# A change to a kernel

A Trainium2 kernel in Tile for eight cores. Each change is traced through the code before it is run; then its result is given, and at the end why.

## The inputs

From the reference program:

~~~python
D_MODEL = 1024
BATCH = 1
SEQ = 256
DEPTH = 4
GRID_W = 64
CTX_LEN = 256
N_MIXERS = 3
N_CONV_LAYERS = (DEPTH + 2) // 3
N_SSM_LAYERS = (DEPTH + 1) // 3
N_ATTN_LAYERS = DEPTH // 3
DEEPNORM_ALPHA = (2 * DEPTH) ** 0.25
DEEPNORM_BETA = (8 * DEPTH) ** -0.25
LN_EPS = 1e-5
RMS_EPS = 1e-6
CONV_WIDTH = 31
SSM_D_INNER = 2 * D_MODEL
SSM_HEAD_DIM = 64
SSM_HEADS = SSM_D_INNER // SSM_HEAD_DIM
SSM_GROUPS = 8
SSM_HPG = SSM_HEADS // SSM_GROUPS
SSM_STATE = 128
SSM_CONV_WIDTH = 5
SSM_CHUNK = 128
SSM_BC = SSM_GROUPS * SSM_STATE
SSM_XBC = SSM_D_INNER + 2 * SSM_BC
SSM_IN = SSM_D_INNER + SSM_XBC + 2 * SSM_HEADS
ATTN_HEAD_DIM = 64
ATTN_HEADS = D_MODEL // ATTN_HEAD_DIM
ATTN_KV_HEADS = 4
ATTN_Q_PER_KV = ATTN_HEADS // ATTN_KV_HEADS
ATTN_QKV = (ATTN_HEADS + 2 * ATTN_KV_HEADS) * ATTN_HEAD_DIM
ATTN_BLOCK = 128
ROPE_THETA = 10000.0
FFN_HIDDEN = -(-8 * D_MODEL // (3 * 256)) * 256
F32 = jnp.float32
kernel_name = "hybrid_conv_ssd_gqa_diffusion_trunk"
~~~

## The kernel

This version passes the check below. Parts that the changes do not touch are left out, as marked.

~~~python
import numpy as np
import ml_dtypes
from concourse import mybir, bass
BF = mybir.dt.bfloat16
F32 = mybir.dt.float32
HF = mybir.dt.float16
ACT = mybir.ActivationFunctionType
OP = mybir.AluOpType
AX = mybir.AxisListType
G = [list(range(8))]
ALL = ("core_a", "core_b", "hbm")
ALPHA = 8.0 ** 0.25
LN_EPS = 1e-5
RMS_EPS = 1e-6
FT = (128, 128, 96)
def input_shard_spec():
    return {
        "x": (None, ALL, None),
        "ctx": (None, ALL, None),
        "ada_w": (None, None, ALL),
        "ada_b": (None, ALL),
        "ffn_w1": (None, None, ALL),
# ... lines 23 to 33 left out
def kernel(tc, ins, outs):
    nc = tc.nc
    V, S, P, T, D = nc.vector, nc.scalar, nc.gpsimd, nc.tensor, nc.sync
# ... lines 37 to 39 left out
    with tc.sbuf_pool(name="const", bufs=1) as cp, tc.sbuf_pool(name="wt", bufs=1) as wp, \
            tc.sbuf_pool(name="xch", bufs=1) as xp, tc.sbuf_pool(name="work", bufs=1) as kp, \
            tc.sbuf_pool(name="ada", bufs=3) as ap_, \
            tc.psum_pool(name="mm", bufs=5) as pm, tc.psum_pool(name="sm", bufs=3) as psm:
        def mm(dt=F32, n=512, p=128):
            return pm.tile([p, n], dt, name="mmps", tag="mm")
        def sm(dt=F32, n=512, p=128):
            return psm.tile([p, n], dt, name="smps", tag="sm")
        def cst(arr, name, dt=BF, eng=D):
            arr = np.ascontiguousarray(arr)
            a = arr.astype(ml_dtypes.bfloat16) if dt == BF else arr.astype(np.float32)
            h = nc.inline_tensor(a, name="c_" + name)
            t = cp.tile(list(a.shape), dt, name=name)
            eng.dma_start(out=t[:], in_=h[:])
            return t
        eye = np.eye(128)
        tri = np.triu(np.ones((128, 128)))
        blk = np.zeros((128, 128))
        blk[0:64, 0:64] = blk[64:, 64:] = 1.0 / 64
        dsel = np.zeros((128, 256))
        for hd in range(4):
            dsel[hd, (hd // 2) * 128 + 64 * (hd % 2):(hd // 2) * 128 + 64 * (hd % 2) + 64] = 1.0
        isel = np.zeros((128, 16))
        for r in range(8):
            for q in (0, 32, 64):
                isel[q + r, r] = 1.0
                isel[q + r, 8 + r] = -1.0
        ident = cst(eye, "ident", eng=S)
        idh = cp.tile([128, 128], HF, name="idh")
        V.tensor_copy(idh[:], ident[:])
        def rows_T(name, parts, n, eng=D, zero=False):
            st = kp.tile([128, 128], BF, name=name + "_r", tag="rowsT", bufs=4)
            if zero:
                V.memset(st[:], 0.0)
            for r0, cnt, src, *cs in parts:
                dst = st[r0:r0 + cnt, cs[0]:cs[1]] if cs else st[r0:r0 + cnt, :]
                if len(cs) > 2:
                    dst = dst.rearrange("o (d f) -> o d f", d=2)
                eng.dma_start(out=dst, in_=src)
            ps = sm(BF)
            T.transpose(ps[:, 0:n], st[0:n, :], ident[0:n, 0:n])
            t = cp.tile([128, n], F32, name=name)
            V.tensor_copy(t[:], ps[:, 0:n])
            return t
        cT = rows_T("cT", [
            (0, 8, ins["c_ctx"][:].rearrange("(k p) -> k p", p=128)),
            (8, 8, ins["c"][0, :].rearrange("(k p) -> k p", p=128)),
            (16, 24, ins["ada_b"][:, :].rearrange("l (j p) -> (l j) p", p=128)),
        ], 40)
        chain = []
        def big(out, in_):
            ins_ = D.dma_start(out=out, in_=in_).ins
            if len(chain) >= 2:
                tc.add_manual_dep(ins_, chain[-2].name, mybir.DependencyInfo(mybir.DependencyClass.Sync, mybir.DependencyReason.DATA),
                                  reason="short queue")
            chain.append(ins_)
        adaw = {}
        def load_ada(i):
            src = ins["ada_w"][i].rearrange("(k p) c -> p k c", p=128)
            for hf in range(2):
                t = ap_.tile([128, 8, 384], BF, name="adaw", tag="adaw")
                big(out=t[:], in_=src[:, :, hf * 384:(hf + 1) * 384])
                adaw[i, hf] = t
        pw1, pw2, w1, w3, w2 = {}, {}, {}, {}, {}
        def load_conv(j):
            t = wp.tile([128, 8, 256], BF, name=f"pw1_{j}", tag="pw1")
            src = ins["conv_pw1_w"][j].rearrange("(k p) c -> p k c", p=128)
            big(out=t[:, :, 0:128], in_=src[:, :, ds(pid * 128, 128)])
            big(out=t[:, :, 128:256], in_=src[:, :, ds(pid * 128 + 1024, 128)])
            pw1[j] = t
            t = wp.tile([128, 8, 128], BF, name=f"pw2_{j}", tag="pw2")
            big(out=t[:], in_=ins["conv_pw2_w"][j].rearrange("(k p) c -> p k c", p=128))
            pw2[j] = t
        def load_ffn(i):
            for d, nm in ((w1, "ffn_w1"), (w3, "ffn_w3")):
                t = wp.tile([128, 8, 352], BF, name=f"{nm}_{i}", tag=nm, bufs=2)
                big(out=t[:], in_=ins[nm][i].rearrange("(k p) c -> p k c", p=128))
                d[i] = t
            t = wp.tile([128, 3, 1024], BF, name=f"w2_{i}", tag="w2", bufs=2)
            src = ins["ffn_w2"][i]
            big(out=t[:, 0:2, :], in_=src[0:256, :].rearrange("(k p) c -> p k c", p=128))
            big(out=t[0:96, 2, :], in_=src[256:352, :])
            w2[i] = t
        hcur = {}
        X0 = {}
        for s, nm in ((0, "ctx"), (1, "x")):
            xr = kp.tile([32, 1024], BF, name="xr", tag=f"zs{s}")
            S.dma_start(out=xr[:], in_=ins[nm][0, :, :])
            ps = sm(BF)
            for k in range(8):
                T.transpose(ps[:, k * 32:(k + 1) * 32], xr[:, k * 128:(k + 1) * 128], ident[0:32, 0:32])
            xb = kp.tile([128, 256], BF, name=f"xb{s}", tag=f"y2{s}")
            V.tensor_copy(xb[:], ps[:, 0:256])
            h = kp.tile([128, 8, 32], F32, name=f"h{s}", tag=f"h{s}", bufs=2)
            V.tensor_copy(h[:].rearrange("p a b -> p (a b)"), ps[:, 0:256])
            hcur[s] = h
            t = xp.tile([128, 8, 256], BF, name=f"X{s}", tag=f"aa_R{s}")
            with tc.collective(replica_groups=G, shared_outs=[t[:]], sems=1, stream=s) as cc:
                inc = cc.remote_dma_broadcast_einops(t[:], xb[:], remote_sem=cc.sems[0], repeat="R p f -> S p R f")
                cc.wait_inc(cc.sems[0], inc, acquire=[t[:]])
            X0[s] = t
        load_ada(0)
        cA = cst(np.concatenate([np.full((128, 128), 1.0 / 1024), np.where(tri > 0, 0.0, -1e30), np.where(tri.T > 0, 0.0, -1e30),
                                 np.full((128, 128), 1.0 / 256), blk, dsel, isel], axis=1), "cA", eng=S)
        ones_ln, nmf, nmb = cA[:, 0:128], cA[:, 128:256], cA[:, 256:384]
        ones256, ones64, dsel, isel = cA[:, 384:512], cA[:, 512:640], cA[:, 640:896], cA[0:72, 896:912]
        load_conv(0)
        dww = rows_T("dww", [
            (0, 62, ins["conv_dw_w"][:, :, :].rearrange("l t c -> (l t) c")),
            (62, 2, ins["conv_dw_b"][:, :]),
            (64, 2, ins["conv_pw2_b"][:, :]),
            (66, 2, ins["conv_pw1_b"][:, ds(pid * 128, 128)]),
            (68, 2, ins["conv_pw1_b"][:, ds(pid * 128 + 1024, 128)]),
        ], 70, eng=S)
        lnv = rows_T("lnv", [
            (0, 32, ins["ln_mix_g"][:, :].rearrange("l (k p) -> (l k) p", p=128)),
            (32, 32, ins["ln_mix_b"][:, :].rearrange("l (k p) -> (l k) p", p=128)),
            (64, 32, ins["ln_ffn_g"][:, :].rearrange("l (k p) -> (l k) p", p=128)),
            (96, 32, ins["ln_ffn_b"][:, :].rearrange("l (k p) -> (l k) p", p=128)),
        ], 128, eng=S)
        eye8 = nc.inline_tensor(np.eye(8, dtype=np.float32), name="c_eye8")
        sel8 = cp.tile([128, 8], F32, name="sel8")
        S.dma_start(out=sel8[:], in_=eye8[ds(pid, 1), :].broadcast_to([128, 8]))
        scw = ins["ssm_conv_w"][0]
        scb = ins["ssm_conv_b"][0]
        sv_parts = [
            (0, 16, ins["conv_norm_g"][:, :].rearrange("l (k p) -> (l k) p", p=128)),
            (16, 16, ins["conv_norm_b"][:, :].rearrange("l (k p) -> (l k) p", p=128)),
        ]
        sv_parts += [
            (32, 5, scw[:, ds(pid * 256, 128)]), (37, 5, scw[:, ds(pid * 256 + 128, 128)]),
            (42, 5, scw[:, ds(pid * 128 + 2048, 128)]), (47, 5, scw[:, ds(pid * 128 + 3072, 128)]),
            (52, 2, scb[ds(pid * 256, 256)].rearrange("(k p) -> k p", p=128)),
# ... lines 173 to 176 left out
        ]
        for r0, nm in ((58, "ssm_a_log"), (59, "ssm_dt_bias")):
            sv_parts.append((r0, 1, ins[nm][0:1, :].rearrange("o (d f) -> o d f", d=2)[:, :, ds(pid * 4, 4)], 0, 8, 2))
        for r0, nm in ((61, "attn_q_norm"), (62, "attn_k_norm")):
            sv_parts.append((r0, 1, ins[nm][0:1, :].unsqueeze(1).broadcast_to([1, 2, 64]), 0, 128, 2))
        sv = rows_T("sv", sv_parts, 63, eng=P, zero=True)
        alog, dtbf, qkg = sv[0:8, 58:59], sv[0:8, 59:60], sv[:, 61:63]
        dcb = cp.tile([4, 1], BF, name="dcb")
        V.tensor_copy(dcb[:], sv[0:4, 60:61])
        ps = sm()
        for t_ in range(2):
            T.matmul(ps[:, t_:t_ + 1], lhsT=dsel[0:4, t_ * 128:t_ * 128 + 128], rhs=dcb[:], start=True, stop=True)
        dcol = cp.tile([128, 2], F32, name="dcol")
        V.tensor_copy(dcol[:], ps[:, 0:2])
        aneg = cp.tile([8, 1], F32, name="aneg")
        S.activation(aneg[:], alog, ACT.Exp)
        V.tensor_scalar(aneg[:], aneg[:], -1.0, None, OP.mult)
        load_ada(1)
        load_ffn(0)
        wz = wp.tile([128, 8, 768], BF, name="wz", tag="wz")
        wdt = wp.tile([128, 8, 8], BF, name="wdt")
        wo_s = wp.tile([128, 2, 1024], BF, name="wo_s")
# ... lines 199 to 202 left out
        big(out=wz[:, :, 640:768], in_=src[:, :, ds(pid * 128 + 5120, 128)])
        big(out=wdt[:, :, 0:4], in_=src[:, :, ds(pid * 4 + 6144, 4)])
        big(out=wdt[:, :, 4:8], in_=src[:, :, ds(pid * 4 + 6176, 4)])
        sgn = cst(np.stack([np.repeat([1.0, -1.0], 4), np.repeat([0.0, 1.0], 4)], axis=1), "sgn", F32, eng=S)
        I8 = cst(np.eye(8), "I8", F32, eng=S)
        big(out=wo_s[:], in_=ins["ssm_out_w"][0].rearrange("(k p) c -> p k c", p=128))
        load_ada(2)
        load_ffn(1)
        wq = wp.tile([128, 8, 320], BF, name="wq")
        src = ins["attn_qkv_w"][0].rearrange("(k p) c -> p k c", p=128)
        kvh = pid // 2
# ... lines 214 to 216 left out
        big(out=wq[:, :, 256:320], in_=src[:, :, ds(kvh * 64 + 1280, 64)])
        pr = np.zeros((128, 128))
        for i in range(64):
            pr[2 * i + 1, 2 * i] = -1.0
            pr[2 * i, 2 * i + 1] = 1.0
        tok = np.arange(256)
        inv = (10000.0 ** (-np.arange(0, 32, 2, dtype=np.float32) / 32)).astype(np.float32)
        ang = np.concatenate([(tok // 64)[:, None] * inv, (tok % 64)[:, None] * inv], axis=1).astype(np.float32)
        ang = np.repeat(ang, 2, axis=1).T
        cF = cst(np.concatenate([pr, np.tile(np.cos(ang), (2, 1)), np.tile(np.sin(ang), (2, 1))], axis=1), "cF", F32)
        prot, cosT, sinT = cF[:, 0:128], cF[:, 128:384], cF[:, 384:640]
        wo_a = wp.tile([128, 8, 128], BF, name="wo_a")
        big(out=wo_a[:], in_=ins["attn_out_w"][0].rearrange("(k p) c -> p k c", p=128))
        load_ada(3)
        load_ffn(2)
        load_conv(1)
        load_ffn(3)
        eps_rms = cp.tile([128, 1], F32, name="eps_rms")
        V.memset(eps_rms[:], RMS_EPS)
        eps_ln = cp.tile([128, 1], F32, name="eps_ln")
        V.memset(eps_ln[:], LN_EPS)
        one_c = cp.tile([128, 1], F32, name="one_c")
        V.memset(one_c[:], 1.0)
        def bc(dst, src_, pat, mode, stream):
            with tc.collective(replica_groups=G, shared_outs=[dst[:]], sems=1, stream=stream) as cc:
                (recv,) = cc.sems
                inc = cc.remote_dma_broadcast_einops(dst[:], src_[:], remote_sem=recv, **{mode: pat})
                cc.wait_inc(recv, inc, acquire=[dst[:]])
        def allgather(src_, shape, dt, tag, stream):
            dst = xp.tile([shape[0], 8] + shape[1:], dt, name="ag_" + tag, tag="ag_" + tag)
            d2 = dst if len(shape) == 2 else None
            bc(dst, src_, "R p f -> S p R f", "repeat", stream)
            return dst
        def a2a(src_, f, tag, stream):
            dst = xp.tile([128, 8, f], HF, name="aa_" + tag, tag="aa_" + tag)
            bc(dst, src_, "R p S f -> S p R f", "rearrange", stream)
            return dst
        lng = {("m", i): (lnv[:, 8 * i:8 * i + 8], lnv[:, 32 + 8 * i:40 + 8 * i]) for i in range(4)}
        lng.update({("f", i): (lnv[:, 64 + 8 * i:72 + 8 * i], lnv[:, 96 + 8 * i:104 + 8 * i]) for i in range(4)})
        silc = cp.tile([128, 8, 2], HF, name="silc")
        for s in range(2):
            S.activation(silc[:, :, s], cT[:, 8 * s:8 * s + 8], ACT.Silu)
        M, GB, nonlocal_sc = {}, {}, {}
        def ada(i):
            ps = sm()
            for j in range(6):
                for k in range(8):
                    T.matmul(ps[:, 2 * j:2 * j + 2], lhsT=adaw[i, j // 3][:, k, (j % 3) * 128:(j % 3 + 1) * 128],
                             rhs=silc[:, k, :], start=(k == 0), stop=(k == 7))
            mine = cp.tile([128, 12], F32, name=f"adm{i}")
            V.tensor_tensor(mine[:].rearrange("p (j s) -> p j s", s=2), ps[:, 0:12].rearrange("p (j s) -> p j s", s=2),
                            cT[:, 16 + 6 * i:22 + 6 * i].unsqueeze(2).broadcast_to([128, 6, 2]), OP.add)
            m = cp.tile([128, 8, 12], F32, name=f"mod{i}")
            bc(m, mine, "R p f -> S p R f", "repeat", "ada")
            M[i] = m[:].rearrange("p r (j s) -> p (r j) s", s=2)
            prep(i)
        def mq(i, q, s):
            return M[i][:, q * 8:(q + 1) * 8, s]
        def prep(i):
            nonlocal_sc[i] = sc = cp.tile([128, 96], F32, name=f"sc{i}")
            V.tensor_scalar(sc[:], M[i].rearrange("p a s -> p (a s)"), 1.0, None, OP.add)
            for q, key in ((0, ("f", i - 1)), (3, ("m", i))):
                if key[1] < 0:
                    continue
                g, b = lng[key]
                t = cp.tile([128, 2, 16], F32, name=f"gb{q}{i}")
                scq = sc[:, q * 16 + 16:q * 16 + 32].rearrange("p (c s) -> p c s", s=2)
                tg, tb_ = (t[:, z, :].rearrange("p (c s) -> p c s", s=2) for z in range(2))
                V.tensor_tensor(tg, scq, g.unsqueeze(2).broadcast_to([128, 8, 2]), OP.mult)
                V.tensor_tensor(tb_, scq, b.unsqueeze(2).broadcast_to([128, 8, 2]), OP.mult)
                V.tensor_tensor(tb_, tb_, M[i][:, q * 8:q * 8 + 8, :], OP.add)
                GB[key] = (tg, tb_)
        def gown(key, i, s):
            t = cp.tile([128, 8], F32, name="go_" + key)
            o = cp.tile([128, 1], F32, name="gr_" + key)
            V.tensor_tensor(t[:], mq(i, 2, s), sel8[:], OP.mult)
            V.tensor_reduce(o[:], t[:], AX.X, OP.add)
            return o
        def bt(ap):
            return ap.unsqueeze(2).broadcast_to([128, 8, 32])
        def bk(ap):
            return ap.unsqueeze(1).broadcast_to([128, 8, 32])
        scr = cp.tile([128, 1], F32, name="scr")
        def table(f):
            S.activation(scr[:], one_c[:], f)
        def stats(r16, r, s):
            sq = kp.tile([128, 8, 32], BF, name="st", tag=f"st{s}")
            S.activation(sq[:], r16[:], ACT.Square)
            ps = sm()
            for k in range(8):
                T.matmul(ps[:, 0:32], lhsT=ones_ln, rhs=r16[:, k, :], start=(k == 0), stop=(k == 7))
            for k in range(8):
                T.matmul(ps[:, 32:64], lhsT=ones_ln, rhs=sq[:, k, :], start=(k == 0), stop=(k == 7))
            var = kp.tile([128, 32], F32, name="var", tag=f"var{s}")
            m2 = kp.tile([128, 32], F32, name="m2", tag=f"m2{s}")
            d = kp.tile([128, 8, 32], F32, name="d", tag=f"d{s}")
            S.activation(m2[:], ps[:, 0:32], ACT.Square)
            V.tensor_tensor(d[:], r[:], bk(ps[:, 0:32]), OP.subtract)
            V.tensor_tensor(var[:], ps[:, 32:64], m2[:], OP.subtract)
            V.tensor_scalar(var[:], var[:], 0.0, None, OP.max)
            S.activation(var[:], var[:], ACT.Ln, bias=eps_ln[:])
            S.activation(var[:], var[:], ACT.Exp, scale=-0.5)
            return d, var
        def post(s, y, lg, GBt, last=False):
            hf = hcur[s][:].rearrange("p a b -> p (a b)")
            r16 = kp.tile([128, 8, 32], HF, name="r16", tag=f"r16{s}")
            r = kp.tile([128, 8, 32], F32, name="r", tag=f"r{s}")
            V.scalar_tensor_tensor(r16[:].rearrange("p a b -> p (a b)"), hf, ALPHA, y, OP.mult, OP.add)
            V.scalar_tensor_tensor(r[:].rearrange("p a b -> p (a b)"), hf, ALPHA, y, OP.mult, OP.add)
            d, rstd = stats(r16, r, s)
            table(ACT.Silu)
            g, b = lng[lg]
            if last:
                h = kp.tile([128, 8, 32], BF, name="hb", tag="hb")
                V.tensor_tensor(r[:], d[:], bt(g), OP.mult)
                V.tensor_tensor(r[:], r[:], bk(rstd[:]), OP.mult)
                V.tensor_tensor(h[:], r[:], bt(b), OP.add)
                return h
            u = kp.tile([128, 8, 32], HF, name="u", tag=f"u{s}", bufs=2)
            V.tensor_tensor(r[:], d[:], bt(GBt[0]), OP.mult)
            V.tensor_tensor(r[:], r[:], bk(rstd[:]), OP.mult)
            V.tensor_tensor(u[:], r[:], bt(GBt[1]), OP.add)
            U = ag_u(u, s)
            h = kp.tile([128, 8, 32], F32, name=f"h{s}", tag=f"h{s}", bufs=2)
            V.tensor_tensor(d[:], d[:], bk(rstd[:]), OP.mult)
            V.tensor_tensor(d[:], d[:], bt(g), OP.mult)
            V.tensor_tensor(h[:], d[:], bt(b), OP.add)
            hcur[s] = h
            return U
        def ag_u(u, s):
            dst = xp.tile([128, 8, 256], HF, name=f"U{s}", tag=f"U{s}")
            bc(dst, u[:].rearrange("p a b -> p (a b)"), "R p f -> S p R f", "repeat", s)
            return dst
        def rhs_k(U, k):
            return U[:, :, k * 32:(k + 1) * 32]
        def v3(ap):
            return ap.rearrange("p (a b) -> p a b", b=32)
        def reduce_rs(R):
            ps = mm()
            for c in range(8):
                T.matmul(ps[:, 0:256], lhsT=idh[:], rhs=R[:, c, :], start=(c == 0), stop=(c == 7))
            return ps[:, 0:256]
        def rowpar(s, ktiles, gate):
            Y = xp.tile([128, 8, 8, 32], HF, name=f"Y{s}", tag=f"Y{s}")
            for c in range(8):
                ps = mm()
                n = len(ktiles)
                for q, (lf, rh) in enumerate(ktiles):
                    T.matmul(ps[:, 0:256], lhsT=lf(c), rhs=rh, start=(q == 0), stop=(q == n - 1))
                if c % 2:
                    S.activation(Y[:, :, c, :], v3(ps[:, 0:256]), ACT.Copy, scale=gate[:, c:c + 1])
                else:
                    V.tensor_scalar(Y[:, :, c, :], v3(ps[:, 0:256]), gate[:, c:c + 1], None, OP.mult)
            return a2a(Y[:].rearrange("p s c t -> p s (c t)"), 256, f"R{s}", s)
        def gate_tile(key, i, q, s):
            return mq(i, q, s)
        def ffn(s, i, U):
            hid = kp.tile([128, 3, 256], HF, name="hid", tag=f"hid{s}")
            for m in range(3):
                n = FT[m]
                p1, p3 = mm(), mm()
                for w, p in ((w1[i], p1), (w3[i], p3)):
                    for k in range(8):
# ... lines 380 to 383 left out
                sl = kp.tile([128, 256], HF, name="sl", tag=f"sl{s}", bufs=2)
                S.activation(sl[0:n, :], p1[0:n, 0:256], ACT.Silu)
                V.tensor_tensor(hid[0:n, m, :], sl[0:n, :], p3[0:n, 0:256], OP.mult)
            kt = [(lambda c, m=m: w2[i][0:FT[m], m, c * 128:(c + 1) * 128], hid[0:FT[m], m, :]) for m in range(3)]
            R = rowpar(s, kt, gate_tile(f"f{i}{s}", i, 5, s))
            yield
            table(ACT.Ln)
            return reduce_rs(R)
        diag = {}
        def build_diag(j):
            t = wp.tile([128, 31, 128], BF, name="diag", tag="diag")
            for tp in range(31):
                V.tensor_scalar(t[:, tp, :], ident[:], dww[:, j * 31 + tp:j * 31 + tp + 1], 0.5, OP.mult, OP.mult)
            diag[j] = t
        def conv(s, i, U):
            j = i // 3
            pg, pa = mm(), mm()
            for o, p in ((128, pg), (0, pa)):
                for k in range(8):
                    T.matmul(v3(p[:, 0:256]), lhsT=pw1[j][:, k, o:o + 128], rhs=rhs_k(U, k), start=(k == 0), stop=(k == 7))
            hb = kp.tile([128, 1], F32, name="hbias", tag=f"hbias{s}")
            V.tensor_scalar(hb[:], dww[:, 68 + j:69 + j], 0.5, None, OP.mult)
            th = kp.tile([128, 256], F32, name="th", tag=f"th{s}")
            S.activation(th[:], pg[:, 0:256], ACT.Tanh, bias=hb[:], scale=0.5)
            av = kp.tile([128, 256], F32, name="av", tag=f"av{s}")
            V.tensor_scalar(av[:], pa[:, 0:256], dww[:, 66 + j:67 + j], None, OP.add)
            vp = kp.tile([128, 286], HF, name="vp", tag=f"vp{s}")
            V.memset(vp[:, 0:15], 0.0)
            V.memset(vp[:, 271:286], 0.0)
            V.scalar_tensor_tensor(vp[:, 15:271], th[:], 1.0, av[:], OP.add, OP.mult)
            yield
            pc = mm()
            for tp in range(31):
                T.matmul(pc[:, 0:256], lhsT=diag[j][:, tp, :], rhs=vp[:, tp:tp + 256], start=(tp == 0), stop=(tp == 30))
            y1 = kp.tile([128, 8, 32], HF, name="y1", tag=f"y1{s}")
            V.tensor_scalar(y1[:].rearrange("p a b -> p (a b)"), pc[:, 0:256], dww[:, 62 + j:63 + j], None, OP.add)
            R1 = a2a(y1[:], 32, f"R1{s}", s)
            yield
            table(ACT.Ln)
            d, rstd = stats(R1, R1, s)
            table(ACT.Silu)
            V.tensor_tensor(d[:], d[:], bt(sv[:, 8 * j:8 * j + 8]), OP.mult)
            V.tensor_tensor(d[:], d[:], bk(rstd[:]), OP.mult)
            V.tensor_tensor(d[:], d[:], bt(sv[:, 16 + 8 * j:24 + 8 * j]), OP.add)
            wn = kp.tile([128, 8, 32], HF, name="wn", tag=f"wn{s}")
            S.activation(wn[:], d[:], ACT.Silu)
            W = ag_u(wn, s)
            yield
            po = mm()
            for k in range(8):
                T.matmul(v3(po[:, 0:256]), lhsT=pw2[j][:, k, :], rhs=rhs_k(W, k), start=(k == 0), stop=(k == 7))
            go = gown(f"{i}{s}", i, s)
            y2 = kp.tile([128, 8, 32], HF, name="y2", tag=f"y2{s}")
            V.tensor_scalar(y2[:].rearrange("p a b -> p (a b)"), po[:, 0:256], dww[:, 64 + j:65 + j], go[:], OP.add, OP.mult)
            R2 = a2a(y2[:], 32, f"R2{s}", s)
            yield
            table(ACT.Ln)
            return R2[:].rearrange("p a b -> p (a b)")
        sdiag = wp.tile([128, 20, 128], BF, name="sdiag")
        cum3s = []
        for s in range(2):
            t = cp.tile([72, 256], BF, name=f"cum3{s}")
# ... lines 446 to 448 left out
        def ssm(s, U):
            zs = kp.tile([128, 2, 256], HF, name="zs", tag=f"zs{s}")
            xp_ = kp.tile([128, 4, 260], HF, name="xpad", tag=f"xpad{s}")
            V.memset(xp_[:, :, 0:2], 0.0)
            V.memset(xp_[:, :, 258:260], 0.0)
            pd = mm()
            for k in range(8):
                T.matmul(v3(pd[0:8, 0:256]), lhsT=wdt[:, k, :], rhs=rhs_k(U, k), start=(k == 0), stop=(k == 7))
# ... lines 457 to 467 left out
            xbc = kp.tile([128, 4, 256], HF, name="xbc", tag=f"xbc{s}")
# ... lines 469 to 474 left out
            dt = kp.tile([8, 256], F32, name="dt", tag=f"th{s}")
            e = kp.tile([8, 256], F32, name="dte", tag=f"av{s}")
# ... lines 477 to 481 left out
            dta = kp.tile([8, 256], F32, name="dta", tag=f"d{s}")
            V.tensor_scalar(dta[:], dt[:], aneg[:], None, OP.mult)
            cum = kp.tile([8, 256], F32, name="cum", tag=f"r{s}")
            V.tensor_tensor_scan(cum[:], dta[:], dta[:], 0.0, OP.add, OP.bypass)
            ce = kp.tile([8, 2], F32, name="ce", tag=f"ce{s}")
# ... lines 487 to 495 left out
            tk = kp.tile([128, 2, 2, 8], F32, name="tk", tag=f"tk{s}")
# ... lines 497 to 508 left out
            xt = kp.tile([128, 2, 256], HF, name="xt", tag=f"xt{s}")
# ... lines 510 to 514 left out
            xd = kp.tile([128, 2, 2, 256], HF, name="xd", tag=f"xd{s}")
# ... lines 516 to 519 left out
            cb = kp.tile([128, 2, 384], BF, name="cb", tag=f"cb{s}")
# ... lines 521 to 527 left out
            if s == 0:
                btk = kp.tile([128, 2, 128], HF, name="btk", tag="btk")
# ... lines 530 to 533 left out
                for dr in range(2):
                    xw = kp.tile([128, 2, 256], HF, name="xw", tag="cs", bufs=2)
# ... lines 536 to 541 left out
                    hT = cp.tile([128, 256], HF, name=f"hT{dr}")
# ... lines 543 to 545 left out
            g2 = kp.tile([128, 2, 256], F32, name="g2", tag=f"g2{s}")
            sq = kp.tile([128, 2, 256], BF, name="sq", tag=f"sq{s}")
            def expand(hd):
# ... lines 549 to 551 left out
                for dr in range(2):
# ... lines 553 to 565 left out
                    L = kp.tile([128, 384], HF, name="L", tag="L", bufs=2)
                    S.activation(L[:], pe[:, 0:384], ACT.Exp)
                    mt = kp.tile([128, 384], BF, name="mt", tag="mt", bufs=4)
# ... lines 569 to 571 left out
                if s == 1:
                    ec = kp.tile([128, 2, 256], HF, name="ec", tag="ec", bufs=2)
                    S.activation(ec[:].rearrange("p a b -> p (a b)"), pc[:], ACT.Exp)
                    cs = kp.tile([128, 2, 256], HF, name="cs", tag="cs", bufs=2)
# ... lines 576 to 580 left out
            for hd in range(5):
                mats = expand(hd) if hd < 4 else None
                if pend is not None:
# ... lines 584 to 587 left out
                    for q, (lh, rh, i0, n) in enumerate(pend):
                        T.matmul(py[rows, i0:i0 + n], lhsT=lh, rhs=rh, start=(q == 0), stop=(q == len(pend) - 1),
                                 skip_group_check=True)
                    if h0 % 2 == 1:
                        t_ = h0 // 2
                        V.scalar_tensor_tensor(g2[:, t_, :], xbc[:, t_, :], dcol[:, t_:t_ + 1], py[:, 0:256], OP.mult, OP.add)
                        V.tensor_tensor(g2[:, t_, :], g2[:, t_, :], zs[:, t_, :], OP.mult)
                        S.activation(sq[:, t_, :], g2[:, t_, :], ACT.Square)
                pend = mats
                if hd in (1, 2):
                    yield
            yield
            pr_ = mm()
            for t_ in range(2):
                T.matmul(pr_[:, 0:256], lhsT=ones256[:], rhs=sq[:, t_, :], start=(t_ == 0), stop=(t_ == 1))
            rs = kp.tile([128, 256], F32, name="rs", tag="rs")
            S.activation(rs[:], pr_[:, 0:256], ACT.Ln, bias=eps_rms[:])
            S.activation(rs[:], rs[:], ACT.Exp, scale=-0.5)
            gn = kp.tile([128, 2, 256], HF, name="gn", tag=f"xt{s}")
            for t_ in range(2):
                V.scalar_tensor_tensor(gn[:, t_, :], g2[:, t_, :], sv[:, 56 + t_:57 + t_], rs[:], OP.mult, OP.mult)
            kt = [(lambda c, m=m: wo_s[:, m, c * 128:(c + 1) * 128], gn[:, m, :]) for m in range(2)]
            R = rowpar(s, kt, gate_tile(f"s{s}", 1, 2, s))
            yield
            table(ACT.Ln)
            return reduce_rs(R)
        kT = cp.tile([128, 512], HF, name="kT")
        vt = cp.tile([128, 4, 64], HF, name="vt")
        ones_h = cp.tile([128, 64], BF, name="ones_h")
        V.memset(ones_h[:], 1.0)
        def rms_rope(ps, gcol, rope, dst):
            sq_ = kp.tile([128, 256], BF, name="asq", tag="asq")
            S.activation(sq_[:], ps[:, 0:256], ACT.Square)
            p = mm()
            T.matmul(p[:, 0:256], lhsT=ones64[:], rhs=sq_[:], start=True, stop=True)
            rs = kp.tile([128, 256], F32, name="ars", tag="rs")
            S.activation(rs[:], p[:, 0:256], ACT.Ln, bias=eps_rms[:])
            S.activation(rs[:], rs[:], ACT.Exp, scale=-0.5)
            if not rope:
                V.scalar_tensor_tensor(dst, ps[:, 0:256], qkg[:, gcol:gcol + 1], rs[:], OP.mult, OP.mult)
                return
            kn = kp.tile([128, 256], F32, name="kn", tag="th0")
            V.scalar_tensor_tensor(kn[:], ps[:, 0:256], qkg[:, gcol:gcol + 1], rs[:], OP.mult, OP.mult)
            p2 = mm()
            T.matmul(p2[:, 0:256], lhsT=prot[:], rhs=kn[:], start=True, stop=True)
            t1 = kp.tile([128, 256], F32, name="rt1", tag="th1")
            V.tensor_tensor(t1[:], kn[:], cosT[:], OP.mult)
            t2 = kp.tile([128, 256], F32, name="rt2", tag="av0")
            V.tensor_tensor(t2[:], p2[:, 0:256], sinT[:], OP.mult)
            V.tensor_tensor(dst, t1[:], t2[:], OP.add)
        def attn_kv(s, U):
            pk = mm()
# ... lines 640 to 645 left out
            vT = kp.tile([64, 256], HF, name="vT", tag="vT")
# ... lines 647 to 651 left out
        def attn_q(U):
# ... lines 653 to 655 left out
            qT = kp.tile([128, 256], HF, name="qT", tag="qT")
# ... lines 657 to 666 left out
            for hd in range(2):
                pT = kp.tile([128, 4, 256], HF, name="pT", tag="pT", bufs=2)
                pTs.append(pT)
                for qt in range(2):
                    p = pss[2 * hd + qt]
                    mx = kp.tile([128, 1], F32, name="mx", tag="mx", bufs=2)
                    V.tensor_reduce(mx[:], p[:], AX.X, OP.max)
                    V.tensor_scalar(mx[:], mx[:], -0.125, None, OP.mult)
                    pb = kp.tile([128, 512], HF, name="pb", tag="ec", bufs=2)
# ... lines 676 to 687 left out
            rd = kp.tile([128, 256], F32, name="rd", tag="rs")
            V.reciprocal(rd[:], pd_[:, 0:256])
            o = kp.tile([128, 256], HF, name="o", tag="o")
            V.tensor_tensor(o[:], po[:, 0:256], rd[:], OP.mult)
            O = xp.tile([128, 8, 256], HF, name="U1", tag="U1")
            bc(O, o[:], "R p f -> S p R f", "repeat", 1)
            yield
            pf = mm()
            for k in range(8):
                T.matmul(pf[:, 0:256], lhsT=wo_a[:, k, :], rhs=O[:, k, :], start=(k == 0), stop=(k == 7))
            go = gown("2a", 2, 1)
            y2 = kp.tile([128, 8, 32], HF, name="y2", tag="y21")
            V.tensor_scalar(y2[:].rearrange("p a b -> p (a b)"), pf[:, 0:256], go[:], None, OP.mult)
            R2 = a2a(y2[:], 32, "R21", 1)
            yield
            table(ACT.Ln)
            return R2[:].rearrange("p a b -> p (a b)")
        def mix_post(s, i, y):
            return post(s, y, ("m", i), [t[:, :, s] for t in GB["m", i]])
        def ffn_post(s, i, y):
            if i == 3:
                return post(s, y, ("f", 3), None, last=True)
            return post(s, y, ("f", i), [t[:, :, s] for t in GB["f", i]])
        def first_u(s):
            U = xp.tile([128, 8, 256], HF, name=f"U{s}", tag=f"U{s}")
            for k in range(8):
                o_, i_ = U[:, :, k * 32:(k + 1) * 32], X0[s][:, :, k * 32:(k + 1) * 32]
                sc, sh = nonlocal_sc[0][:, 16 + 2 * k + s:17 + 2 * k + s], M[0][:, k, s:s + 1]
                if k % 2:
                    S.activation(o_, i_, ACT.Identity, scale=sc, bias=sh)
                else:
                    V.tensor_scalar(o_, i_, sc, sh, OP.mult, OP.add)
            return U
        def trunk(s):
            U = first_u(s)
            y = yield from conv(s, 0, U)
            U = mix_post(s, 0, y)
            yield
            y = yield from ffn(s, 0, U)
            U = ffn_post(s, 0, y)
            yield
            y = yield from ssm(s, U)
            U = mix_post(s, 1, y)
            yield
            y = yield from ffn(s, 1, U)
            U = ffn_post(s, 1, y)
            yield
            attn_kv(s, U)
            if s == 0:
                return
            y = yield from attn_q(U)
            U = mix_post(1, 2, y)
            yield
            y = yield from ffn(1, 2, U)
            U = ffn_post(1, 2, y)
            yield
            y = yield from conv(1, 3, U)
            U = mix_post(1, 3, y)
            yield
            y = yield from ffn(1, 3, U)
            return ffn_post(1, 3, y)
        sd = lambda m, tp: V.tensor_scalar(sdiag[:, m * 5 + tp, :], ident[:], sv[:, 32 + m * 5 + tp:33 + m * 5 + tp], None, OP.mult)
        extra = {
            4: [lambda: ada(1)],
            6: [lambda m=m, tp=tp: sd(m, tp) for m in range(4) for tp in range(5)],
            16: [lambda: ada(2)],
            24: [lambda: ada(3)],
            25: [lambda: build_diag(1)],
        }
        with tc.manual_schedule(engines={mybir.EngineType.PE, mybir.EngineType.SP}):
            ada(0)
            build_diag(0)
            live = {0: trunk(0), 1: trunk(1)}
            n, hb = 0, None
            while live:
                for s in (0, 1):
                    if s not in live:
                        continue
                    try:
                        next(live[s])
                    except StopIteration as e_:
                        del live[s]
                        hb = e_.value
                n += 1
                for f in extra.get(n, ()):
                    f()
        fin = kp.tile([128, 256], BF, name="fin", tag="wn1")
        ps = sm(BF)
        for k in range(8):
            T.transpose(ps[32 * (k // 2):32 * (k // 2) + 32, (k % 2) * 128:(k % 2) * 128 + 128], hb[:, k, :], ident[:])
        V.tensor_copy(fin[:], ps[:, 0:256])
        og = xp.tile([128, 8, 256], BF, name="og", tag="U1")
# ... lines 780 to 784 left out
~~~

## The check

Each version is built for the chip and then run in the instruction-level simulator with its race detector on. The run must end, and the outputs must be finite and agree with the reference within bounds. A version can fail by a data race, a semaphore race, a deadlock, NaN or inf, wrong values, a read of memory that it has not written, or a refusal by the build. The simulator fills memory that was never written with NaN and refuses most reads of bytes that still belong to an earlier tile. Tile gives a tile its slot at its first write; tiles of one tag take their slots in the order in which the code first writes them, while other ready work may be reordered; a deadlock over slots is found when the kernel is built.

## Change 1, to the kernel above

~~~diff
--- before.py
+++ after.py
@@ -40,7 +40,8 @@
     with tc.sbuf_pool(name="const", bufs=1) as cp, tc.sbuf_pool(name="wt", bufs=1) as wp, \
             tc.sbuf_pool(name="xch", bufs=1) as xp, tc.sbuf_pool(name="work", bufs=1) as kp, \
             tc.sbuf_pool(name="ada", bufs=3) as ap_, \
-            tc.psum_pool(name="mm", bufs=5) as pm, tc.psum_pool(name="sm", bufs=3) as psm:
+            tc.psum_pool(name="mm", bufs=5) as pm, tc.psum_pool(name="sm", bufs=3) as psm, \
+            tc.manual_schedule(engines={mybir.EngineType.PE, mybir.EngineType.SP, mybir.EngineType.Activation}):
         def mm(dt=F32, n=512, p=128):
             return pm.tile([p, n], dt, name="mmps", tag="mm")
         def sm(dt=F32, n=512, p=128):
@@ -76,11 +77,18 @@
                 if len(cs) > 2:
                     dst = dst.rearrange("o (d f) -> o d f", d=2)
                 eng.dma_start(out=dst, in_=src)
-            ps = sm(BF)
-            T.transpose(ps[:, 0:n], st[0:n, :], ident[0:n, 0:n])
             t = cp.tile([128, n], F32, name=name)
-            V.tensor_copy(t[:], ps[:, 0:n])
+            def fin():
+                ps = sm(BF)
+                T.transpose(ps[:, 0:n], st[0:n, :], ident[0:n, 0:n])
+                V.tensor_copy(t[:], ps[:, 0:n])
+            finish[name] = fin
             return t
+        finish = {}
+        xrs = {}
+        for s, nm in ((0, "ctx"), (1, "x")):
+            xrs[s] = kp.tile([32, 1024], BF, name="xr", tag=f"zs{s}")
+            S.dma_start(out=xrs[s][:], in_=ins[nm][0, :, :])
         cT = rows_T("cT", [
             (0, 8, ins["c_ctx"][:].rearrange("(k p) -> k p", p=128)),
             (8, 8, ins["c"][0, :].rearrange("(k p) -> k p", p=128)),
@@ -120,11 +128,16 @@
             big(out=t[:, 0:2, :], in_=src[0:256, :].rearrange("(k p) c -> p k c", p=128))
             big(out=t[0:96, 2, :], in_=src[256:352, :])
             w2[i] = t
+        load_ada(0)
+        load_conv(0)
         hcur = {}
         X0 = {}
-        for s, nm in ((0, "ctx"), (1, "x")):
-            xr = kp.tile([32, 1024], BF, name="xr", tag=f"zs{s}")
-            S.dma_start(out=xr[:], in_=ins[nm][0, :, :])
+        finish["cT"]()
+        silc = cp.tile([128, 8, 2], HF, name="silc")
+        for s in range(2):
+            S.activation(silc[:, :, s], cT[:, 8 * s:8 * s + 8], ACT.Silu)
+        for s in range(2):
+            xr = xrs[s]
             ps = sm(BF)
             for k in range(8):
                 T.transpose(ps[:, k * 32:(k + 1) * 32], xr[:, k * 128:(k + 1) * 128], ident[0:32, 0:32])
@@ -138,19 +151,19 @@
                 inc = cc.remote_dma_broadcast_einops(t[:], xb[:], remote_sem=cc.sems[0], repeat="R p f -> S p R f")
                 cc.wait_inc(cc.sems[0], inc, acquire=[t[:]])
             X0[s] = t
-        load_ada(0)
-        cA = cst(np.concatenate([np.full((128, 128), 1.0 / 1024), np.where(tri > 0, 0.0, -1e30), np.where(tri.T > 0, 0.0, -1e30),
-                                 np.full((128, 128), 1.0 / 256), blk, dsel, isel], axis=1), "cA", eng=S)
-        ones_ln, nmf, nmb = cA[:, 0:128], cA[:, 128:256], cA[:, 256:384]
-        ones256, ones64, dsel, isel = cA[:, 384:512], cA[:, 512:640], cA[:, 640:896], cA[0:72, 896:912]
-        load_conv(0)
         dww = rows_T("dww", [
             (0, 62, ins["conv_dw_w"][:, :, :].rearrange("l t c -> (l t) c")),
             (62, 2, ins["conv_dw_b"][:, :]),
             (64, 2, ins["conv_pw2_b"][:, :]),
             (66, 2, ins["conv_pw1_b"][:, ds(pid * 128, 128)]),
             (68, 2, ins["conv_pw1_b"][:, ds(pid * 128 + 1024, 128)]),
-        ], 70, eng=S)
+            (70, 16, ins["conv_norm_g"][:, :].rearrange("l (k p) -> (l k) p", p=128)),
+            (86, 16, ins["conv_norm_b"][:, :].rearrange("l (k p) -> (l k) p", p=128)),
+        ], 102, eng=S)
+        cA = cst(np.concatenate([np.full((128, 128), 1.0 / 1024), np.where(tri > 0, 0.0, -1e30), np.where(tri.T > 0, 0.0, -1e30),
+                                 np.full((128, 128), 1.0 / 256), blk, dsel, isel], axis=1), "cA", eng=S)
+        ones_ln, nmf, nmb = cA[:, 0:128], cA[:, 128:256], cA[:, 256:384]
+        ones256, ones64, dsel, isel = cA[:, 384:512], cA[:, 512:640], cA[:, 640:896], cA[0:72, 896:912]
         lnv = rows_T("lnv", [
             (0, 32, ins["ln_mix_g"][:, :].rearrange("l (k p) -> (l k) p", p=128)),
             (32, 32, ins["ln_mix_b"][:, :].rearrange("l (k p) -> (l k) p", p=128)),
@@ -160,13 +173,11 @@
         eye8 = nc.inline_tensor(np.eye(8, dtype=np.float32), name="c_eye8")
         sel8 = cp.tile([128, 8], F32, name="sel8")
         S.dma_start(out=sel8[:], in_=eye8[ds(pid, 1), :].broadcast_to([128, 8]))
+        load_ada(1)
+        load_ffn(0)
         scw = ins["ssm_conv_w"][0]
         scb = ins["ssm_conv_b"][0]
         sv_parts = [
-            (0, 16, ins["conv_norm_g"][:, :].rearrange("l (k p) -> (l k) p", p=128)),
-            (16, 16, ins["conv_norm_b"][:, :].rearrange("l (k p) -> (l k) p", p=128)),
-        ]
-        sv_parts += [
             (32, 5, scw[:, ds(pid * 256, 128)]), (37, 5, scw[:, ds(pid * 256 + 128, 128)]),
             (42, 5, scw[:, ds(pid * 128 + 2048, 128)]), (47, 5, scw[:, ds(pid * 128 + 3072, 128)]),
             (52, 2, scb[ds(pid * 256, 256)].rearrange("(k p) -> k p", p=128)),
@@ -179,20 +190,22 @@
             sv_parts.append((r0, 1, ins[nm][0:1, :].rearrange("o (d f) -> o d f", d=2)[:, :, ds(pid * 4, 4)], 0, 8, 2))
         for r0, nm in ((61, "attn_q_norm"), (62, "attn_k_norm")):
             sv_parts.append((r0, 1, ins[nm][0:1, :].unsqueeze(1).broadcast_to([1, 2, 64]), 0, 128, 2))
-        sv = rows_T("sv", sv_parts, 63, eng=P, zero=True)
+        sv = rows_T("sv", sv_parts, 63, zero=True)
+        sgn = cst(np.stack([np.repeat([1.0, -1.0], 4), np.repeat([0.0, 1.0], 4)], axis=1), "sgn", F32)
+        I8 = cst(np.eye(8), "I8", F32)
         alog, dtbf, qkg = sv[0:8, 58:59], sv[0:8, 59:60], sv[:, 61:63]
         dcb = cp.tile([4, 1], BF, name="dcb")
-        V.tensor_copy(dcb[:], sv[0:4, 60:61])
-        ps = sm()
-        for t_ in range(2):
-            T.matmul(ps[:, t_:t_ + 1], lhsT=dsel[0:4, t_ * 128:t_ * 128 + 128], rhs=dcb[:], start=True, stop=True)
         dcol = cp.tile([128, 2], F32, name="dcol")
-        V.tensor_copy(dcol[:], ps[:, 0:2])
         aneg = cp.tile([8, 1], F32, name="aneg")
-        S.activation(aneg[:], alog, ACT.Exp)
-        V.tensor_scalar(aneg[:], aneg[:], -1.0, None, OP.mult)
-        load_ada(1)
-        load_ffn(0)
+        def prep_ssm():
+            finish["sv"]()
+            V.tensor_copy(dcb[:], sv[0:4, 60:61])
+            ps = sm()
+            for t_ in range(2):
+                T.matmul(ps[:, t_:t_ + 1], lhsT=dsel[0:4, t_ * 128:t_ * 128 + 128], rhs=dcb[:], start=True, stop=True)
+            V.tensor_copy(dcol[:], ps[:, 0:2])
+            S.activation(aneg[:], alog, ACT.Exp)
+            V.tensor_scalar(aneg[:], aneg[:], -1.0, None, OP.mult)
         wz = wp.tile([128, 8, 768], BF, name="wz", tag="wz")
         wdt = wp.tile([128, 8, 8], BF, name="wdt")
         wo_s = wp.tile([128, 2, 1024], BF, name="wo_s")
@@ -203,11 +216,9 @@
         big(out=wz[:, :, 640:768], in_=src[:, :, ds(pid * 128 + 5120, 128)])
         big(out=wdt[:, :, 0:4], in_=src[:, :, ds(pid * 4 + 6144, 4)])
         big(out=wdt[:, :, 4:8], in_=src[:, :, ds(pid * 4 + 6176, 4)])
-        sgn = cst(np.stack([np.repeat([1.0, -1.0], 4), np.repeat([0.0, 1.0], 4)], axis=1), "sgn", F32, eng=S)
-        I8 = cst(np.eye(8), "I8", F32, eng=S)
         big(out=wo_s[:], in_=ins["ssm_out_w"][0].rearrange("(k p) c -> p k c", p=128))
+        load_ffn(1)
         load_ada(2)
-        load_ffn(1)
         wq = wp.tile([128, 8, 320], BF, name="wq")
         src = ins["attn_qkv_w"][0].rearrange("(k p) c -> p k c", p=128)
         kvh = pid // 2
@@ -227,9 +238,9 @@
         prot, cosT, sinT = cF[:, 0:128], cF[:, 128:384], cF[:, 384:640]
         wo_a = wp.tile([128, 8, 128], BF, name="wo_a")
         big(out=wo_a[:], in_=ins["attn_out_w"][0].rearrange("(k p) c -> p k c", p=128))
-        load_ada(3)
         load_ffn(2)
         load_conv(1)
+        load_ada(3)
         load_ffn(3)
         eps_rms = cp.tile([128, 1], F32, name="eps_rms")
         V.memset(eps_rms[:], RMS_EPS)
@@ -253,9 +264,6 @@
             return dst
         lng = {("m", i): (lnv[:, 8 * i:8 * i + 8], lnv[:, 32 + 8 * i:40 + 8 * i]) for i in range(4)}
         lng.update({("f", i): (lnv[:, 64 + 8 * i:72 + 8 * i], lnv[:, 96 + 8 * i:104 + 8 * i]) for i in range(4)})
-        silc = cp.tile([128, 8, 2], HF, name="silc")
-        for s in range(2):
-            S.activation(silc[:, :, s], cT[:, 8 * s:8 * s + 8], ACT.Silu)
         M, GB, nonlocal_sc = {}, {}, {}
         def ada(i):
             ps = sm()
@@ -269,6 +277,9 @@
             m = cp.tile([128, 8, 12], F32, name=f"mod{i}")
             bc(m, mine, "R p f -> S p R f", "repeat", "ada")
             M[i] = m[:].rearrange("p r (j s) -> p (r j) s", s=2)
+            if i == 0:
+                finish["dww"]()
+                finish["lnv"]()
             prep(i)
         def mq(i, q, s):
             return M[i][:, q * 8:(q + 1) * 8, s]
@@ -314,8 +325,7 @@
             V.tensor_tensor(d[:], r[:], bk(ps[:, 0:32]), OP.subtract)
             V.tensor_tensor(var[:], ps[:, 32:64], m2[:], OP.subtract)
             V.tensor_scalar(var[:], var[:], 0.0, None, OP.max)
-            S.activation(var[:], var[:], ACT.Ln, bias=eps_ln[:])
-            S.activation(var[:], var[:], ACT.Exp, scale=-0.5)
+            S.activation(var[:], var[:], ACT.Abs_reciprocal_sqrt, bias=eps_ln[:])
             return d, var
         def post(s, y, lg, GBt, last=False):
             hf = hcur[s][:].rearrange("p a b -> p (a b)")
@@ -387,7 +397,7 @@
             kt = [(lambda c, m=m: w2[i][0:FT[m], m, c * 128:(c + 1) * 128], hid[0:FT[m], m, :]) for m in range(3)]
             R = rowpar(s, kt, gate_tile(f"f{i}{s}", i, 5, s))
             yield
-            table(ACT.Ln)
+            table(ACT.Abs_reciprocal_sqrt)
             return reduce_rs(R)
         diag = {}
         def build_diag(j):
@@ -419,12 +429,12 @@
             V.tensor_scalar(y1[:].rearrange("p a b -> p (a b)"), pc[:, 0:256], dww[:, 62 + j:63 + j], None, OP.add)
             R1 = a2a(y1[:], 32, f"R1{s}", s)
             yield
-            table(ACT.Ln)
+            table(ACT.Abs_reciprocal_sqrt)
             d, rstd = stats(R1, R1, s)
             table(ACT.Silu)
-            V.tensor_tensor(d[:], d[:], bt(sv[:, 8 * j:8 * j + 8]), OP.mult)
+            V.tensor_tensor(d[:], d[:], bt(dww[:, 70 + 8 * j:78 + 8 * j]), OP.mult)
             V.tensor_tensor(d[:], d[:], bk(rstd[:]), OP.mult)
-            V.tensor_tensor(d[:], d[:], bt(sv[:, 16 + 8 * j:24 + 8 * j]), OP.add)
+            V.tensor_tensor(d[:], d[:], bt(dww[:, 86 + 8 * j:94 + 8 * j]), OP.add)
             wn = kp.tile([128, 8, 32], HF, name="wn", tag=f"wn{s}")
             S.activation(wn[:], d[:], ACT.Silu)
             W = ag_u(wn, s)
@@ -437,7 +447,7 @@
             V.tensor_scalar(y2[:].rearrange("p a b -> p (a b)"), po[:, 0:256], dww[:, 64 + j:65 + j], go[:], OP.add, OP.mult)
             R2 = a2a(y2[:], 32, f"R2{s}", s)
             yield
-            table(ACT.Ln)
+            table(ACT.Abs_reciprocal_sqrt)
             return R2[:].rearrange("p a b -> p (a b)")
         sdiag = wp.tile([128, 20, 128], BF, name="sdiag")
         cum3s = []
@@ -601,15 +611,14 @@
             for t_ in range(2):
                 T.matmul(pr_[:, 0:256], lhsT=ones256[:], rhs=sq[:, t_, :], start=(t_ == 0), stop=(t_ == 1))
             rs = kp.tile([128, 256], F32, name="rs", tag="rs")
-            S.activation(rs[:], pr_[:, 0:256], ACT.Ln, bias=eps_rms[:])
-            S.activation(rs[:], rs[:], ACT.Exp, scale=-0.5)
+            S.activation(rs[:], pr_[:, 0:256], ACT.Abs_reciprocal_sqrt, bias=eps_rms[:])
             gn = kp.tile([128, 2, 256], HF, name="gn", tag=f"xt{s}")
             for t_ in range(2):
                 V.scalar_tensor_tensor(gn[:, t_, :], g2[:, t_, :], sv[:, 56 + t_:57 + t_], rs[:], OP.mult, OP.mult)
             kt = [(lambda c, m=m: wo_s[:, m, c * 128:(c + 1) * 128], gn[:, m, :]) for m in range(2)]
             R = rowpar(s, kt, gate_tile(f"s{s}", 1, 2, s))
             yield
-            table(ACT.Ln)
+            table(ACT.Abs_reciprocal_sqrt)
             return reduce_rs(R)
         kT = cp.tile([128, 512], HF, name="kT")
         vt = cp.tile([128, 4, 64], HF, name="vt")
@@ -621,8 +630,7 @@
             p = mm()
             T.matmul(p[:, 0:256], lhsT=ones64[:], rhs=sq_[:], start=True, stop=True)
             rs = kp.tile([128, 256], F32, name="ars", tag="rs")
-            S.activation(rs[:], p[:, 0:256], ACT.Ln, bias=eps_rms[:])
-            S.activation(rs[:], rs[:], ACT.Exp, scale=-0.5)
+            S.activation(rs[:], p[:, 0:256], ACT.Abs_reciprocal_sqrt, bias=eps_rms[:])
             if not rope:
                 V.scalar_tensor_tensor(dst, ps[:, 0:256], qkg[:, gcol:gcol + 1], rs[:], OP.mult, OP.mult)
                 return
@@ -700,7 +708,7 @@
             V.tensor_scalar(y2[:].rearrange("p a b -> p (a b)"), pf[:, 0:256], go[:], None, OP.mult)
             R2 = a2a(y2[:], 32, "R21", 1)
             yield
-            table(ACT.Ln)
+            table(ACT.Abs_reciprocal_sqrt)
             return R2[:].rearrange("p a b -> p (a b)")
         def mix_post(s, i, y):
             return post(s, y, ("m", i), [t[:, :, s] for t in GB["m", i]])
@@ -748,20 +756,20 @@
             return ffn_post(1, 3, y)
         sd = lambda m, tp: V.tensor_scalar(sdiag[:, m * 5 + tp, :], ident[:], sv[:, 32 + m * 5 + tp:33 + m * 5 + tp], None, OP.mult)
         extra = {
-            4: [lambda: ada(1)],
-            6: [lambda m=m, tp=tp: sd(m, tp) for m in range(4) for tp in range(5)],
-            16: [lambda: ada(2)],
+            3: [lambda: ada(1)],
+            6: [prep_ssm] + [lambda m=m, tp=tp: sd(m, tp) for m in range(4) for tp in range(5)],
+            15: [lambda: ada(2)],
             24: [lambda: ada(3)],
-            25: [lambda: build_diag(1)],
+            26: [lambda: build_diag(1)],
         }
-        with tc.manual_schedule(engines={mybir.EngineType.PE, mybir.EngineType.SP}):
+        if True:
             ada(0)
             build_diag(0)
             live = {0: trunk(0), 1: trunk(1)}
             n, hb = 0, None
             while live:
                 for s in (0, 1):
-                    if s not in live:
+                    if s not in live or s > n:
                         continue
                     try:
                         next(live[s])
~~~

### Trace

1. Hunks in order.
- A `tc.manual_schedule` over PE, SP and Activation now opens with the pools; before it covered PE and SP from `ada(0)` on.
- `rows_T` defers the transpose and copy into `finish[name]`.
- The `xr` loads (tags zs0, zs1) move ahead of `cT`.
- `load_ada(0)`, `load_conv(0)`, `finish["cT"]` and `silc` move ahead of the X exchange.
- `dww` grows from 70 to 102 rows with the conv norm vectors; `cA` follows it.
- `load_ada(1)` and `load_ffn(0)` precede `sv`. `sv` moves from P to D and loses rows 0 to 31; `sgn` and `I8` move to D.
- `prep_ssm` wraps the dcb/dcol/aneg work. `load_ffn(1)` and `load_ada(2)` swap; `load_ada(3)` goes after `load_conv(1)`.
- `ada(0)` finishes `dww` and `lnv`.
- Ln plus Exp becomes `ACT.Abs_reciprocal_sqrt` in three places, and `table` follows.
- The extras change to 3, 6, 15, 24, 26; stream 1 starts one trip late.

2. Does each deferred table have its bytes before its first read? `cT` is finished before the `silc` activations and before `ada(0)` adds `cT[:, 16 + 6 * i:22 + 6 * i]`. `dww` is first read by `build_diag(0)`, after `ada(0)`. `lnv` is first read in `prep(0)`, and `finish["lnv"]()` stands just above `prep(i)`. `sv` is read by `prep_ssm`, by `sd` in the same n=6 list after it, and by ssm and attention. Conv no longer reads it. The slices `alog`, `dtbf` and `qkg` are only access patterns when taken.

3. Are all staged rows written? `dww`: 0-61, 62-63, 64-65, 66-67, 68-69, 70-85, 86-101, so 102 rows, and the transpose reads `st[0:102]`. The columns 70+8j to 78+8j and 86+8j to 94+8j give 70-85 and 86-101 for j = 0, 1. `sv` still has `zero=True`, so its dropped rows 0-31 hold zeros. The tag `rowsT` has 4 buffers for cT, dww, lnv and sv: no reuse at all.

4. Can the SP queue issue the `sv` parts? The Trainium skill's DMA page allows a cast only from GpSimd. The stage is bf16. The neighbouring conv and bias vectors already reach bf16 stages through S and D, and `wdt`, `xr` and the weights are bf16 without a cast. The input dtypes of `ssm_a_log` and the other `sv` sources are not printed. `big` already uses `ds(pid ...)` on D. `sgn` and `I8` are float32 on both sides. Nothing printed shows a cast; some doubt remains.

5. Does SP in code order deadlock on slots? The `adaw` tag has 3.
- ada 0 takes slots 0 and 1, ada(1) half 0 takes slot 2. ada(1) half 1 waits for the j<3 matmuls of `ada(0)`, which need `cT`, `silc` and adaw[0,0], all earlier on SP or on other queues.
- `load_ffn(0)`, sv, sgn, I8, the ssm weights and `load_ffn(1)` follow; ffn tags have 2 buffers, so none waits.
- `load_ada(2)`: half 0 takes the slot of adaw[0,1]; half 1 waits for `ada(1)` at n=3, which of the SP loads needs only earlier ones, already behind it.
- `load_ffn(2)` waits for both ffn 0 calls; `load_conv(1)` for both first convs; `load_ada(3)` for `ada(1)` and `ada(2)` at n=15; `load_ffn(3)` for both ffn 1 calls.
- `ada(2)`, the convs and ffn 1 need nothing later on SP than `load_ada(2)`. The chain dependency points two loads back. No cycle over the printed loads.

6. Would a collective put something on SP behind `load_ffn(3)`? The printed `bc` names no engine. If its wait sat on SP, `ada(0)` would stand behind loads that need ffn 1. The printed code does not say so, and this cannot be charged; it is the main residual risk.

7. Activation in code order: ident, `xr` and silc (needs cT from D, PE, V), then the dww, cA, lnv and sel8 DMAs, then the trunk. silc needs nothing later on Activation. PE order is cT transpose, X transposes, ada(0) matmuls, dww and lnv transposes; each has its producer earlier in code. For the data alone, the sequential order is itself feasible.

8. The trips with the late start. Stream 0's k-th `next` falls in trip k, stream 1's in trip k+1, and `extra[n]` runs after trip n.
- By the printed yields `GB["f", 0]` is needed at stream 0's 7th `next` (conv 1-4, mix_post 5, ffn 6, post 7): `ada(1)` at 3 is earlier.
- By the same printed yields ssm starts at the 8th: `prep_ssm` at 6 is earlier.
- `GB["f", 1]` needs `ada(2)`. Printed yields alone would put it at the 14th `next`, against 15. Yet the old value 16 demanded the 17th or later, so left-out lines hold at least three more yields. 15 is safer than 16.
- `ada(3)` stays at 24 while its reader, stream 1, is one trip later.
- `build_diag(1)` at 25 served a stream 1 `next` numbered 26 or more; that is now trip 27 or more, and 26 precedes it.

9. Does the skew break a shared tile? Stream 0 writes kT, vt, hT and btk, and now leads further. For `mt` (4 buffers), stream 0 may hold two across a yield; stream 1 then writes two for head 0. Its head 1 pair waits for the `py` matmuls on head 0, which PE reaches without that pair. A resumed stream 0 similarly frees its pending pair on PE after expand's matmuls. `cs`, `L` and `ec` follow the heads. `py` may be held by stream 0 across a yield, leaving 4 of 5 `mm` buffers for stream 1, where the two streams could formerly both hold one.

10. Stream end: `s > n` skips only s=1 at n=0. Stream 0 returns after `attn_kv`, stream 1 last, so `hb` is stream 1's result.

11. New activation: var is clamped at 0 before `bias=eps_ln[:]`, and mean squares are nonnegative, so arguments are positive. The ScalarE skill page warns of accuracy for Rsqrt and Reciprocal, and does not name this function. Input is float32 from SBUF or PSUM, output SBUF: legal. The value matches exp(-0.5 ln(v+eps)).

12. Names and space: `fin` the function is local to `rows_T`. `dsel` in `prep_ssm` resolves to the `cA` slice. `dww` grows by 128 bytes per partition.

13. No certain fault stands. The riskiest new access is the in-order SP queue blocking on `adaw` slots, closed by `ada(1)` and `ada(2)` needing only earlier loads; next is the deferred `sv`, closed by `6: [prep_ssm] + ...`. The unprinted engine of the collectives and the new function leave some doubt. The forecast is a pass.

Verdict before the run: it passes the check (chance of passing: 70 in 100).

### Result

The version passed the check.

## Why change 1 passed

A near version read memory that it had not written, or went out of bounds:

~~~text
concourse.bass_interp.WorkerFailure: Worker process crashed during simulation: 1 (exit code 1), 2 (exit code 1), 3 (exit code 1), 5 (exit code 1), 6 (exit code 1), 7 (exit code 1), 8 (exit code 1)
Worker 1 raised RuntimeError: Attempt to read data for sbuf tensor lnv_206 (id: 27) accessed memory that's uninitialized
(The other workers' errors are in this exception's `raised`, and on stderr.)
~~~

From that version to this one:

~~~diff
--- before.py
+++ after.py
@@ -278,4 +278,7 @@
             bc(m, mine, "R p f -> S p R f", "repeat", "ada")
             M[i] = m[:].rearrange("p r (j s) -> p (r j) s", s=2)
+            if i == 0:
+                finish["dww"]()
+                finish["lnv"]()
             prep(i)
         def mq(i, q, s):
@@ -754,5 +757,4 @@
         sd = lambda m, tp: V.tensor_scalar(sdiag[:, m * 5 + tp, :], ident[:], sv[:, 32 + m * 5 + tp:33 + m * 5 + tp], None, OP.mult)
         extra = {
-            1: [finish["lnv"]],
             3: [lambda: ada(1)],
             6: [prep_ssm] + [lambda m=m, tp=tp: sd(m, tp) for m in range(4) for tp in range(5)],
@@ -763,5 +765,4 @@
         if True:
             ada(0)
-            finish["dww"]()
             build_diag(0)
             live = {0: trunk(0), 1: trunk(1)}
~~~

The deferral makes `t` in `rows_T` a tile that nothing writes until its `fin` runs. The tightest place is `lnv`: `ada(0)` ends in `prep(0)`, which skips the key `("f", -1)` but takes `lng["m", 0]`, that is `lnv[:, 0:8]` and `lnv[:, 32:40]`, and multiplies both into the `gb` tile. `finish["lnv"]()`, called for `i == 0` immediately above `prep(i)`, puts the transpose and the `V.tensor_copy` into `t` before those reads in code order, so Tile sees a write followed by a read and makes the read wait.

The near version had `1: [finish["lnv"]]` in `extra`. That list runs after the first trip, while `ada(0)` runs before the `while` loop, so the copy came after the read in the program and nothing could order it first. Its message, "sbuf tensor lnv_206 ... uninitialized", names the tensor but not the instruction; in the printed code the only reads of `lnv` ahead of that copy are the two `V.tensor_tensor` multiplies in `prep(0)`, since the first trip of stream 0 stops in `conv` before any `post`. The rule comes from the check (unwritten memory may as a rule not be read) and from the code's order. In the kernel before the change, `rows_T` transposed and copied at once, which protected `lnv`.

On a chip. No chip run of this version is shown, and a pass in the simulator leaves that open.

The trace in hindsight. Step 2 decided it: it names `prep(0)` as the first reader of `lnv` and `finish["lnv"]()` above `prep(i)` as the writer. The recount agrees: `dww` fills 102 rows, the printed yields alone put `GB["f", 0]` at the 7th `next` and `GB["f", 1]` at the 14th, and three more reach the 17th. Step 8's yield inference and step 9's account of `mt` and `py` rest partly on left-out lines. Step 13 ranks the `adaw` slots first, though the near failure was at `lnv`. The pass settles the doubt on casts in step 4 and slots in step 5, and that on the activation in step 11 for the checker only. Step 6's doubt falls partly by rule: `cc.wait_inc` by default holds no engine; the engine that issues the sends remains unprinted.

To carry over. When a change defers the write of a table into a closure, list every reader reached through helpers and aliases, such as `lng` inside `prep`, and check that the closure is called before the first of them in program order.
